# A change to a kernel

A Trainium2 kernel in raw Bass. Each change is traced through the code before it is run; then its result is given, and at the end why.

## The reference

~~~python
import jax, jax.numpy as jnp
from jax import lax
import numpy as np
D_MODEL = 1024
BATCH = 1
SEQ = 1024
DEPTH = 1
N_META = 16
BLOCK = 128
META_PAD = BLOCK - N_META
CONV_CH = 256
CONV_K = 31
POOL_CH = 256
POOL_WINDOWS = (2, 4, 8, 16)
POOL_GROUPS = 4
POOL_GC = POOL_CH // POOL_GROUPS
POOL_OUT = D_MODEL // POOL_GROUPS
ATT_HEADS = 4
HEAD_DIM = 128
ATT_W = ATT_HEADS * HEAD_DIM
N_BRANCH = 3
D_IN = 2 * CONV_CH + POOL_CH + 3 * ATT_W + N_BRANCH * D_MODEL
D_FF = 3 * D_MODEL
FFN_K = 3
EPS = 1e-6
kernel_name = "hybrid_conv_pool_stickbreak_gated"
def rms_norm(x, g):
    x32 = x.astype(jnp.float32)
    y = x32 * lax.rsqrt(jnp.mean(x32 * x32, axis=-1, keepdims=True) + EPS)
    return y.astype(x.dtype) * g
def layer_norm(x, g, b):
    x32 = x.astype(jnp.float32)
    mu = jnp.mean(x32, axis=-1, keepdims=True)
    xc = x32 - mu
    y = xc * lax.rsqrt(jnp.mean(xc * xc, axis=-1, keepdims=True) + EPS)
    return y.astype(x.dtype) * g + b
def causal_dwconv(x, w, b):
    k, c = w.shape
    y = lax.conv_general_dilated(
        x, w[:, None, :].astype(x.dtype), window_strides=(1,), padding=[(k - 1, 0)],
        dimension_numbers=("NWC", "WIO", "NWC"), feature_group_count=c)
    return y + b
def conv_module(u, dw_w, dw_b, ln_g, ln_b, w_out, b_out):
    a, gate = jnp.split(u, 2, axis=-1)
    h = a * jax.nn.sigmoid(gate)
    h = causal_dwconv(h, dw_w, dw_b)
    h = layer_norm(h, ln_g, ln_b)
    h = jax.nn.silu(h)
    return h @ w_out + b_out
def pool_mixer(p, w_grp, scale):
    b, l, _ = p.shape
    p32 = p.astype(jnp.float32)
    csum = jnp.cumsum(p32, axis=1)
    pos = jnp.arange(l, dtype=jnp.float32)[:, None]
    groups = []
    for g, w in enumerate(POOL_WINDOWS):
        sl = slice(g * POOL_GC, (g + 1) * POOL_GC)
        cg = csum[..., sl]
        lag = jnp.pad(cg, ((0, 0), (w, 0), (0, 0)))[:, :l]
        mean = (cg - lag) / jnp.minimum(pos + 1.0, float(w))
        groups.append(mean - p32[..., sl])
    pooled = jnp.stack(groups, axis=2).astype(p.dtype)
    y = jnp.einsum("blgc,gcd->blgd", pooled, w_grp).reshape(b, l, D_MODEL)
    return y * scale
def stick_breaking_attention(q, k, v):
    b, l, h, dh = q.shape
    pad = ((0, 0), (META_PAD, 0), (0, 0), (0, 0))
    qp = jnp.pad(q.astype(jnp.float32) * (HEAD_DIM ** -0.5), pad).transpose(0, 2, 1, 3)
    kp = jnp.pad(k.astype(jnp.float32), pad).transpose(0, 2, 1, 3)
    vp = jnp.pad(v.astype(jnp.float32), pad).transpose(0, 2, 1, 3)
    lp = l + META_PAD
    n_blocks = lp // BLOCK
    tri = jnp.asarray(np.tril(np.ones((BLOCK, BLOCK), np.float32), -1))
    outs = []
    for i in range(n_blocks):
        nk = i + 1
        kl = nk * BLOCK
        qb = qp[:, :, i * BLOCK:(i + 1) * BLOCK]
        z = jnp.einsum("bhqd,bhkd->bhqk", qb, kp[:, :, :kl])
        qpos = i * BLOCK + jnp.arange(BLOCK)
        kpos = jnp.arange(kl)
        valid = (kpos[None, :] < qpos[:, None]) & (kpos[None, :] >= META_PAD)
        log_keep = jnp.where(valid, jax.nn.log_sigmoid(-z), 0.0)
        lk = log_keep.reshape(b, h, BLOCK, nk, BLOCK)
        within = jnp.einsum("bhqnj,js->bhqns", lk, tri)
        blk_sum = jnp.sum(lk, axis=-1)
        blk_tri = jnp.asarray(np.tril(np.ones((nk, nk), np.float32), -1))
        later = jnp.einsum("bhqm,mn->bhqn", blk_sum, blk_tri)
        log_keep_after = (within + later[..., None]).reshape(b, h, BLOCK, kl)
        a = jnp.where(valid, jnp.exp(z + log_keep + log_keep_after), 0.0)
        outs.append(jnp.einsum("bhqk,bhkd->bhqd", a, vp[:, :, :kl]))
    out = jnp.concatenate(outs, axis=2)
    out = out.transpose(0, 2, 1, 3).reshape(b, lp, h * dh)[:, META_PAD:]
    return out.astype(q.dtype)
def gated_conv_mlp(x, w_up, dw_w, dw_b, w_down):
    u = x @ w_up
    u = causal_dwconv(u, dw_w, dw_b)
    gate, val = jnp.split(u, 2, axis=-1)
    return (jax.nn.gelu(gate) * val) @ w_down
def _w(key, shape, fan_in):
    return jax.random.normal(key, shape, jnp.float32) * (fan_in ** -0.5)
def setup_inputs(seed: int = 0) -> dict:
    key = jax.random.key(seed)
    ks = jax.random.split(key, 24)
    L = DEPTH
    return {
        "x": jax.random.normal(ks[0], (BATCH, SEQ, D_MODEL), jnp.float32),
        "meta": jax.random.normal(ks[1], (N_META, D_MODEL), jnp.float32),
        "norm1": 1.0 + 0.02 * jax.random.normal(ks[2], (L, D_MODEL), jnp.float32),
        "w_in": _w(ks[3], (L, D_MODEL, D_IN), D_MODEL),
        "conv_dw_w": _w(ks[4], (L, CONV_K, CONV_CH), CONV_K),
        "conv_dw_b": 0.02 * jax.random.normal(ks[5], (L, CONV_CH), jnp.float32),
        "conv_ln_g": 1.0 + 0.02 * jax.random.normal(ks[6], (L, CONV_CH), jnp.float32),
        "conv_ln_b": 0.02 * jax.random.normal(ks[7], (L, CONV_CH), jnp.float32),
        "w_conv_out": _w(ks[8], (L, CONV_CH, D_MODEL), CONV_CH),
        "b_conv_out": 0.02 * jax.random.normal(ks[9], (L, D_MODEL), jnp.float32),
        "w_pool_grp": _w(ks[10], (L, POOL_GROUPS, POOL_GC, POOL_OUT), POOL_GC),
        "pool_scale": 1.0 + 0.02 * jax.random.normal(ks[11], (L, D_MODEL), jnp.float32),
        "w_attn_out": _w(ks[12], (L, ATT_W, D_MODEL), ATT_W),
        "w_o": _w(ks[13], (L, D_MODEL, D_MODEL), D_MODEL),
        "norm2": 1.0 + 0.02 * jax.random.normal(ks[14], (L, D_MODEL), jnp.float32),
        "w_up": _w(ks[15], (L, D_MODEL, 2 * D_FF), D_MODEL),
        "ffn_dw_w": _w(ks[16], (L, FFN_K, 2 * D_FF), FFN_K),
        "ffn_dw_b": 0.02 * jax.random.normal(ks[17], (L, 2 * D_FF), jnp.float32),
        "w_down": _w(ks[18], (L, D_FF, D_MODEL), D_FF),
        "final_norm": 1.0 + 0.02 * jax.random.normal(ks[19], (D_MODEL,), jnp.float32),
    }
def reference(x, meta, norm1, w_in, conv_dw_w, conv_dw_b, conv_ln_g, conv_ln_b, w_conv_out, b_conv_out,
              w_pool_grp, pool_scale, w_attn_out, w_o, norm2, w_up, ffn_dw_w, ffn_dw_b, w_down, final_norm):
    b = x.shape[0]
    h = jnp.concatenate([jnp.broadcast_to(meta[None].astype(x.dtype), (b, N_META, D_MODEL)), x], axis=1)
    l = h.shape[1]
    splits = [2 * CONV_CH, 2 * CONV_CH + POOL_CH, 2 * CONV_CH + POOL_CH + ATT_W,
              2 * CONV_CH + POOL_CH + 2 * ATT_W, 2 * CONV_CH + POOL_CH + 3 * ATT_W]
    for i in range(DEPTH):
        hn = rms_norm(h, norm1[i])
        proj = hn @ w_in[i]
        u_conv, u_pool, q, k, v, gates = jnp.split(proj, splits, axis=-1)
        y_a = conv_module(u_conv, conv_dw_w[i], conv_dw_b[i], conv_ln_g[i], conv_ln_b[i],
                          w_conv_out[i], b_conv_out[i])
        y_b = pool_mixer(u_pool, w_pool_grp[i], pool_scale[i])
        att = stick_breaking_attention(q.reshape(b, l, ATT_HEADS, HEAD_DIM),
                                       k.reshape(b, l, ATT_HEADS, HEAD_DIM),
                                       v.reshape(b, l, ATT_HEADS, HEAD_DIM))
        y_c = att @ w_attn_out[i]
        g = jax.nn.sigmoid(gates).reshape(b, l, N_BRANCH, D_MODEL)
        mixed = g[:, :, 0] * y_a + g[:, :, 1] * y_b + g[:, :, 2] * y_c
        h = h + mixed @ w_o[i]
        h = h + gated_conv_mlp(rms_norm(h, norm2[i]), w_up[i], ffn_dw_w[i], ffn_dw_b[i], w_down[i])
    return rms_norm(h, final_norm)[:, N_META:]
_drawn_inputs = setup_inputs
def setup_inputs(seed=0):
    import zlib
    import numpy as np
    out = dict(_drawn_inputs(seed))
    spreads = {}
    factors = {'norm1': 3.889,
     'conv_dw_b': 23.767,
     'conv_ln_g': 60.136,
     'conv_ln_b': 64.0,
     'b_conv_out': 46.184,
     'pool_scale': 6.392,
     'norm2': 13.122,
     'ffn_dw_b': 12.816,
     'final_norm': 8.053}
    for name, (base, spread) in spreads.items():
        noise = np.random.default_rng([zlib.crc32(name.encode()), seed]).standard_normal(out[name].shape)
        drawn = base * np.exp(spread * noise) if base else spread * noise
        out[name] = __import__('jax').numpy.asarray(drawn.astype(out[name].dtype))
    for name, factor in factors.items():
        out[name] = (out[name] * factor).astype(out[name].dtype)
    return out
~~~

## The kernel

This version passes the check below. Parts that the changes do not touch are left out, as marked.

~~~python
import concourse.bass as bass
from concourse import mybir
from contextlib import ExitStack
def hybrid_trunk_kernel(nc, x, meta, norm1, w_in, conv_dw_w, conv_dw_b, conv_ln_g, conv_ln_b, w_conv_out,
                        b_conv_out, w_pool_grp, pool_scale, w_attn_out, w_o, norm2, w_up, ffn_dw_w,
                        ffn_dw_b, w_down, final_norm, out):
    f32, f32r = mybir.dt.float32, mybir.dt.float32r
    ALU, ACT = mybir.AluOpType, mybir.ActivationFunctionType
    COPY = ACT.Copy
    P = 128
    SEQ, DM = x.shape[1], x.shape[2]
    NMETA = meta.shape[0]
    T = NMETA + SEQ
    KC = DM // P
    NT = -(-T // P)
    TP = NT * P
    REST = T - (NT - 1) * P
    TAPS, CONV = conv_dw_w.shape[1], conv_dw_w.shape[2]
    CC = CONV // P
    GRPS, GC, GOUT = w_pool_grp.shape[1:]
    POOLC = GRPS * GC
    WINDOWS = (2, 4, 8, 16)
    ATTW = w_attn_out.shape[1]
    DH = P
    HEADS = ATTW // DH
    FF = w_down.shape[1]
    FC = FF // P
    FTAPS = ffn_dw_w.shape[1]
    EPS = 1e-6
    SCALE = float(DH) ** -0.5
# ... lines 31 to 37 stand in the diff
    TILES = [(i, n) for i in range(T // QW) for n in reversed(range((QW * (i + 1) - 2) // P + 1))]
    LAST = [n == 0 for _, n in TILES]
    FIRST = [k == 0 or TILES[k - 1][0] != TILES[k][0] for k in range(len(TILES))]
    MASKED = [P * n + P - 1 >= QW * i for i, n in TILES]
    NS = len(TILES)
    STEPS = NS * HEADS
# ... lines 44 to 51 stand in the diff
    C_CW = C_CB + 3 * CC
    C_FW = C_CW + TAPS * CC
    C_FB = C_FW + FTAPS * 2 * FC
    NCOL = C_FB + 2 * FC
    SLOT_Q0 = 2 * CC
    SLOT_ATT = SLOT_Q0 + 3
    SLOT_MIX = SLOT_ATT + 3 * (HEADS - 1) + POOLC // P
    SLOT_OUT = SLOT_MIX + 4 * KC
    SLOT_FFN = SLOT_OUT + KC
    HALF_SLOTS = 6 + KC // 2
    SLOT_END = SLOT_FFN + 2 * FC + FC // 3 * (KC // 2)
    UNIT_Q0 = NU * SLOT_Q0
    UNIT_ATT = UNIT_Q0 + 3 * NU
# ... lines 65 to 109 left out
    with ctx:
# ... lines 111 to 126 left out
        stat = take("stat", [P, 4 * NT])
# ... lines 128 to 137 left out
        R = base[0]
        U, UP = T * B, TP * B
        assert R + 20 * T * B <= nc.sbuf_usable_end, (R, nc.sbuf_usable_end)
        xn = place("xn", [P, NT, DM], f32, R)
# ... lines 142 to 149 left out
        v_hi = place("v_hi", [P, NT, DH], f32r, R_V)
        v_lo = place("v_lo", [P, NT, DH], f32r, R_V + UP)
# ... lines 152 to 186 left out
        x_again = place("x_again", [P, NT - 1, DM], f32, ATT)
        h2 = place("h2", [P, KC, T], f32, R)
        x_last = place("x_last", [P, DM], f32, R + 8 * U)
# ... lines 190 to 204 left out
        psum = ctx.enter_context(nc.psum_tensor("psum", [P, 8, 512], f32))
        PZ, PU, PO = [3, 4], [5, 6], 7
        def sem(name):
            return ctx.enter_context(nc.semaphore(name))
        x_in = [sem(f"x_in{g}") for g in range(3)]
# ... lines 210 to 215 left out
        ident_set = sem("ident_set")
# ... lines 217 to 233 left out
        hn_done = sem("hn_done")
        w_hi_done = sem("w_hi_done")
        w_lo_done = sem("w_lo_done")
        unit_done = sem("unit_done")
        act_freed = sem("act_freed")
        dve_freed = sem("dve_freed")
# ... lines 240 to 300 left out
        def unit_bank(j):
            return j % NU
        @block.sync
        def _(sp_eng):
            e = sp_eng
            def load(n, src, dst, again=0):
                if not (isinstance(n, int) and n < 2):
                    e.wait_ge(w_lo_done, n - 1)
                e.dma_start(dst, src).then_inc(raw_in[again], 16)
            def at_col(value):
                if isinstance(value, int):
                    return value
                return e.snap(value)
            def w_tile(w, col, width=P):
                return w[0].rearrange("(k p) n -> p k n", p=P)[:, :, bass.ds(col, width)]
            def full(s):
                return raw[s][:, :, :]
            first = NMETA
# ... lines 319 to 329 stand in the diff
                load(2 * c + 1, w_tile(w_in, CONV + c * P), full(1), 1)
            for j, col in enumerate((COL_V, COL_K, COL_Q)):
                n = SLOT_Q0 + j
                load(n, w_tile(w_in, col), full(n % 2), n % 2)
            for h in range(HEADS):
                cs = [c + (h + 1) * DH for c in (COL_V, COL_K, COL_Q)] if h < HEADS - 1 else \
                     [COL_POOL + c * P for c in range(POOLC // P)]
                for j, col in enumerate(cs):
                    n = slot_att(h, j)
                    load(n, w_tile(w_in, col), full(n % 2), n % 2)
            def load_gate(c, br):
                col = at_col(c * P + (COL_GATE + br * DM))
                e.wait_ge(w_lo_done, c * 4 + (SLOT_MIX + br - 1))
# ... lines 343 to 357 left out
            e.wait_ge(unit_done, UNIT_OUT)
# ... lines 359 to 361 left out
            e.dma_start(x_again[:, 1:NT - 1, :],
                        x[0, a:a + (NT - 2) * P, :].rearrange("(i p) d -> p i d", p=P)).then_inc(x_again_in, 16)
            e.dma_start(x_last[0:REST, :], x[0, SEQ - REST:SEQ, :]).then_inc(x_again_in, 16)
# ... lines 365 to 391 left out
                e.wait_ge(stored[s], 16 * len(range(s, SEQ // P, 3)))
        @block.gpsimd
        def _(e):
            def split_lo(n):
                s = n % 2
                e.wait_ge(w_hi_done, n + 1)
                e.tensor_tensor(wl[s][:, :, :], raw[s][:, :, :], wh[s][:, :, :].bitcast(f32), ALU.subtract)\
                    .then_inc(w_lo_done, 1)
            def split_lo_at(s, n, tiles=KC):
                e.wait_ge(w_hi_done, n + 1)
                e.tensor_tensor(wl[s][:, 0:tiles, :], raw[s][:, 0:tiles, :], wh[s][:, 0:tiles, :].bitcast(f32),
                                ALU.subtract).then_inc(w_lo_done, 1)
# ... lines 404 to 410 stand in the diff
            e.wait_ge(masks32_set, 1)
            e.affine_select(out=mask32[:, 0, :], in_=mask32[:, 0, :], compare_op=ALU.is_ge, fill=0.0, base=0,
                            pattern=[[-1, P]], channel_multiplier=1).then_inc(masks32_set, 1)
            e.affine_select(out=mask32[:, 1, :], in_=mask32[:, 1, :], compare_op=ALU.is_gt, fill=0.0, base=0,
                            pattern=[[1, P]], channel_multiplier=-1).then_inc(masks32_set, 1)
            e.memset(glu[:, :, 0:TAPS - 1], 0.0).then_inc(glu_pad_set, 1)
            e.iota(inv_cnt[:, :, :], pattern=[[0, CC], [1, LEFT]], base=1, channel_multiplier=0,
                   allow_small_or_imprecise_dtypes=True).then_inc(cnt_set, 1)
            split_lo(0)
            split_lo(1)
            e.wait_ge(xt_done, KC * len(GROUPS))
            for s in range(2):
# ... lines 423 to 435 left out
            def lo_pieces(t):
                for n, piece in split_pieces(t, 2, len(PIECES)):
# ... lines 438 to 441 left out
                    if piece == len(PIECES) - 1:
                        ins.then_inc(w_lo_done, 1)
# ... lines 444 to 488 left out
        def _(e):
            raw_count = [0, 0]
            def split_hi(n, tiles=KC, dmas=1):
                s = n % 2
                raw_count[s] += 16 * dmas
                e.wait_ge(raw_in[s], raw_count[s])
                if n >= 2:
                    e.wait_ge(unit_done, slot_left(n - 2))
                e.activation(wh[s][:, 0:tiles, :], raw[s][:, 0:tiles, :], COPY).then_inc(w_hi_done, 1)
            def split_hi_at(s, left, raw_value, tiles=KC):
                e.wait_ge(raw_in[s], raw_value)
                e.wait_ge(unit_done, left)
                e.activation(wh[s][:, 0:tiles, :], raw[s][:, 0:tiles, :], COPY).then_inc(w_hi_done, 1)
            def rows_in(slot, at, count, src):
                e.dma_start(rows[at:at + count, slot, :], src).then_inc(params_in, 16)
            n_params = 0
            for at, p in ((C_N1, norm1), (C_N2, norm2), (C_BC, b_conv_out), (C_PS, pool_scale)):
                rows_in(0, at, KC, p[0].rearrange("(k p) -> k p", p=P))
                n_params += 1
            for at, p in ((C_CB, conv_dw_b), (C_LG, conv_ln_g), (C_LB, conv_ln_b)):
                rows_in(0, at, CC, p[0].rearrange("(k p) -> k p", p=P))
                n_params += 1
            rows_in(0, C_CW, TAPS * CC, conv_dw_w[0].rearrange("t (k p) -> (t k) p", p=P))
            fw = ffn_dw_w[0].rearrange("t (k p) -> (t k) p", p=P)
            rows_in(1, 0, P, fw[0:P, :])
# ... lines 514 to 520 stand in the diff
                        e.wait_ge(cols_set, 1)
                    e.wait_ge(xt_done, n + 1)
                    e.activation(hn_hi[:, k, c0:c0 + cn], psum[:, 3 + n % 4, 0:cn], COPY,
# ... lines 524 to 539 stand in the diff
            split_hi(1)
            for g in range(3):
                if g < 2:
                    token_stats(g + 1)
                hn_hi_group(g)
# ... lines 545 to 556 stand in the diff
                e.wait_ge(unit_done, u + 1)
                e.activation(dst[:, t0:t0 + tw], psum[:, unit_bank(u), 0:tw], COPY, scale=scale)\
                    .then_inc(evac_hi, 1)
            seen_masks = [0]
            def log_of(t):
                b_ = soft[t % 2]
                e.wait_ge(z_copied, t + 1)
                if MASKED[t % NS]:
                    seen_masks[0] += 1
                    e.wait_ge(z_masked, seen_masks[0])
                if t >= 2:
                    e.wait_ge(sp_done, t - 1)
# ... lines 569 to 573 left out
            def copy_z(t):
# ... lines 575 to 577 left out
                e.activation(zs[t % 3][:, :], psum[:, PZ[t % 2], 0:QW], COPY).then_inc(z_copied, 1)
            for j in range(2):
# ... lines 580 to 582 left out
                split_hi(SLOT_Q0 + j + 2)
# ... lines 584 to 589 left out
            def v_hi_group(h, g):
                u = unit_att(h) + g
                i0, ni = VGROUPS[g]
                e.wait_ge(unit_done, u + 1)
                e.activation(v_hi[:, i0:i0 + ni, :],
                             psum[:, unit_bank(u), 0:ni * P].rearrange("p (n d) -> p n d", d=DH), COPY)\
                    .then_inc(evac_hi, 1)
            def hi_pieces(t):
                for n, piece in split_pieces(t, 0, 2):
                    s, half = n % 2, KC // 2
                    if piece == 0:
                        raw_count[s] += 16
                        e.wait_ge(raw_in[s], raw_count[s])
                        e.wait_ge(unit_done, slot_left(n - 2))
# ... lines 604 to 609 left out
            split_hi(SLOT_Q0 + 4)
# ... lines 611 to 636 left out
            def gate_evac(c, j):
                t0, tw = THIRD[j % NU]
                u = c * (6 * NU) + (UNIT_MIX + j)
                e.wait_ge(unit_done, u + 1)
                e.activation(gate[:, j // NU, t0:t0 + tw], psum[:, unit_bank(j), 0:tw], ACT.Sigmoid)\
                    .then_inc(act_freed, 1)
            def splits_mix(c, which):
# ... lines 644 to 646 left out
                if which == 1:
                    e.wait_ge(raw_in[1], c * 48 + (RAW_MIX[1] + 32))
                    e.wait_ge(unit_done, left)
# ... lines 650 to 658 left out
            def load_branch_tiles(c):
                e.wait_ge(w_lo_done, c * 4 + (SLOT_MIX + 2))
# ... lines 661 to 665 left out
            for tt, (t0, tw) in enumerate(THIRD):
# ... lines 667 to 671 left out
            for tt, (t0, tw) in enumerate(THIRD):
                e.wait_ge(var_done, tt + 1)
                e.activation(std_cv[:, t0:t0 + tw], psum[:, (PU[1], PO, PZ[0])[tt], 0:tw], ACT.Sqrt,
# ... lines 675 to 699 left out
            e.wait_ge(unit_done, UNIT_OUT)
            for tt, (t0, tw) in enumerate(THIRD):
                e.wait_ge(mix_done, NU * (KC - 1) + tt + 1)
                for k in range(0, KC, KC // 2):
                    e.activation(mix_hi[:, k:k + KC // 2, t0:t0 + tw], mixed[:, k:k + KC // 2, t0:t0 + tw], COPY)\
                        .then_inc(mix_hi_done, 1)
            raw_count[0] = RAW_MIX[0] + 32 * KC
            raw_count[1] = RAW_MIX[1] + 48 * KC
            order = [(m, tt) for tt in range(NU) for m in range(2)]
            def h2_copy(i, m, tt):
                t0, tw = THIRD[tt]
                e.wait_ge(unit_done, UNIT_OUT + i + 1)
                if i == 0:
# ... lines 713 to 719 stand in the diff
                        e.wait_ge(ssum_done, m - 1)
                    dst = sq_sum if m == 0 else sq_h
                    e.activation(dst[:, c0:c0 + cn], h2[:, m, c0:c0 + cn], ACT.Square).then_inc(sqh_done, 1)
            for i, (m, tt) in enumerate(order):
                h2_copy(i, m, tt)
            split_hi(SLOT_OUT + 2)
            split_hi(SLOT_OUT + 3)
            for m in range(2, KC):
                for tt in range(NU):
                    h2_copy(NU * m + tt, m, tt)
                split_hi(SLOT_OUT + m + 2)
                if m == 2:
# ... lines 732 to 738 stand in the diff
                for k in range(KC):
                    n = q * KC + k
                    e.wait_ge(scaled_done, n + 1)
                    e.activation(hn_hi[:, k, c0:c0 + cn], scaled[n % 2][:, 0:cn], COPY,
                                 scale=cols[:, C_N2 + k:C_N2 + k + 1]).then_inc(hn2_hi_done, 1)
            RAW_FFN = list(raw_count)
            def up_tile(ch, e6, which, u):
                j = ch + which * FC
                tile_n = 2 * ch + which
                if not isinstance(ch, int) or tile_n >= 2:
                    e.wait_ge(conv_done, tile_n - 1)
                if (not isinstance(ch, int) or ch >= 2) and which == 0:
# ... lines 751 to 754 left out
                for tt, (t0, tw) in enumerate(THIRD):
                    e.wait_ge(unit_done, u + (tt + 1))
# ... lines 757 to 766 left out
            def half_body(it6, half, chunks, total_it, last=False):
# ... lines 768 to 778 left out
                for m in range(KC // 2):
# ... lines 780 to 782 left out
                    tiles = 6 if s + 2 < count else KC
                    split_hi_at(s % 2, u0 + (2 * NU * chunks + 2 * NU * (m + 1)), r0[s % 2] + 16 * (s // 2 + 1), tiles)
# ... lines 785 to 794 left out
            def std_out(i):
                e.wait_ge(mso_done, i + 1)
                e.activation(stat[:, NT + i:NT + i + 1], stat[:, NT + i:NT + i + 1], ACT.Sqrt).then_inc(stdo_done, 1)
            for i in range(SEQ // P):
                e.wait_ge(ht_done, i + 1)
                if i >= 2:
                    e.wait_ge(sso_done, i - 1)
                e.activation(sq_out[i % 2][:, :].rearrange("p (a n) -> p a n", a=2), psum[:, 2 * (i % 4):2 * (i % 4) + 2, :],
                             ACT.Square, accum_out=stat[:, i:i + 1]).then_inc(sso_done, 1)
                if i >= 1:
                    std_out(i - 1)
            std_out(SEQ // P - 1)
        @block.vector
        def _(e):
            e.wait_ge(masks32_set, 3)
            e.tensor_copy(neg_tri[:, :], mask32[:, 0, :]).then_inc(masks_set, 1)
            e.tensor_copy(neg_rest[:, :], mask32[:, 1, :]).then_inc(masks_set, 1)
            e.wait_ge(cols_t, 3)
# ... lines 813 to 830 stand in the diff
                    e.scalar_tensor_tensor(out=hn_lo[:, k, c0:c0 + cn], in0=psum[:, 3 + n % 4, 0:cn],
                                           scalar=cols[:, C_N1 + k:C_N1 + k + 1],
                                           in1=hn_hi[:, k, c0:c0 + cn].bitcast(f32),
                                           op0=ALU.mult, op1=ALU.subtract).then_inc(hn_done, 1)
            norm_group(0)
            for g in range(3):
                if g < 2:
                    norm_group(g + 1)
                hn_lo_group(g)
            def glu_third(c, tt):
                t0, tw = THIRD[tt]
                n = NU * c + tt
                e.wait_ge(sig_done, n + 1)
                e.tensor_tensor(glu[:, c, TAPS - 1 + t0:TAPS - 1 + t0 + tw], psum[:, unit_bank(2 * n), 0:tw],
                                sig[n % 2][:, 0:tw], ALU.mult).then_inc(dve_freed, 2)
            def conv_tap(i):
# ... lines 847 to 850 left out
                if tap == 0:
                    e.wait_ge(dve_freed, 2 * NU * (c + 1))
# ... lines 853 to 873 left out
            def qk_lo(u, dst, hi, tt, scale):
                t0, tw = THIRD[tt]
                hi_seen[0] += 1
                e.wait_ge(evac_hi, hi_seen[0])
                e.scalar_tensor_tensor(out=dst[:, t0:t0 + tw], in0=psum[:, unit_bank(u), 0:tw], scalar=scale,
                                       in1=hi[:, t0:t0 + tw].bitcast(f32), op0=ALU.mult, op1=ALU.subtract)\
                    .then_inc(dve_freed, 1)
            def copy_unit(u, dst):
                e.wait_ge(unit_done, u + 1)
                e.tensor_copy(dst, psum[:, unit_bank(u), 0:dst.shape[-1]]).then_inc(dve_freed, 1)
# ... lines 884 to 895 left out
            for j in range(3):
                for tt, (t0, tw) in enumerate(THIRD):
# ... lines 898 to 906 left out
            def v_lo_group(h, g):
                u = unit_att(h) + g
                i0, ni = VGROUPS[g]
                hi_seen[0] += 1
                e.wait_ge(evac_hi, hi_seen[0])
                e.tensor_tensor(v_lo[:, i0:i0 + ni, :],
                                psum[:, unit_bank(u), 0:ni * P].rearrange("p (n d) -> p n d", d=DH),
                                v_hi[:, i0:i0 + ni, :].bitcast(f32), ALU.subtract).then_inc(dve_freed, 1)
            v_lo_group(0, 0)
            v_lo_group(0, 1)
            for h in range(HEADS):
                for idx in range(NS):
# ... lines 919 to 933 left out
                    for f in fill_ended(h, idx):
                        u = unit_att(h) + NU + f
                        t0, tw = THIRD[f % NU]
# ... lines 937 to 957 left out
            for tt, (t0, tw) in enumerate(THIRD):
                e.wait_ge(mu_done, tt + 1)
                for cc in range(CC):
                    e.scalar_tensor_tensor(out=cv[:, cc, t0:t0 + tw], in0=psum[:, (PZ[0], PZ[1], PU[0])[tt], 0:tw],
# ... lines 962 to 999 left out
            for tt, (t0, tw) in enumerate(THIRD):
# ... lines 1001 to 1009 left out
            def mix_chunk(c):
                bc = cols[:, bass.ds(c + C_BC, 1)]
                ps = cols[:, bass.ds(c + C_PS, 1)]
                for tt, (t0, tw) in enumerate(THIRD):
# ... lines 1014 to 1017 left out
                    e.wait_ge(unit_done, u + 1)
                    e.tensor_tensor(g2, psum[:, 0, 0:tw], g2, ALU.mult).then_inc(dve_freed, 1)
                    e.wait_ge(unit_done, u + 2)
                    e.scalar_tensor_tensor(out=g1, in0=psum[:, 1, 0:tw], scalar=ps, in1=g1,
                                           op0=ALU.mult, op1=ALU.mult).then_inc(dve_freed, 1)
                    e.wait_ge(dve_freed, c * (3 * NU) + (DVE_MIX + 3 * tt + 2))
                    e.tensor_tensor(g1, g1, g2, ALU.add).then_inc(mix_chain, 1)
                    e.wait_ge(unit_done, u + 3)
                    e.scalar_tensor_tensor(out=g0, in0=psum[:, 2, 0:tw], scalar=bc, in1=g0,
                                           op0=ALU.add, op1=ALU.mult).then_inc(dve_freed, 1)
                    e.wait_ge(dve_freed, c * (3 * NU) + (DVE_MIX + 3 * tt + 3))
                    e.wait_ge(mix_chain, c * NU + (tt + 1))
                    e.tensor_tensor(mixed[:, bass.ds(c, 1), t0:t0 + tw].rearrange("p a n -> p (a n)"), g0, g1, ALU.add)\
                        .then_inc(mix_done, 1)
            with e.Fori(0, KC) as c:
                mix_chunk(c)
            for tt, (t0, tw) in enumerate(THIRD):
                for b_, k in enumerate(range(0, KC, KC // 2)):
                    e.wait_ge(mix_hi_done, 2 * tt + b_ + 1)
                    e.tensor_tensor(mix_lo[:, k:k + KC // 2, t0:t0 + tw], mixed[:, k:k + KC // 2, t0:t0 + tw],
# ... lines 1038 to 1044 stand in the diff
                    e.tensor_tensor(h2[:, m, c0:c0 + cn], h2[:, m, c0:c0 + cn], psum[:, PZ[0] + n % 5, 0:cn], ALU.add)\
                        .then_inc(res_done, 1)
                if m >= 2:
                    mm = m - 1
                    e.wait_ge(sqh_done, mm + 1)
# ... lines 1050 to 1062 stand in the diff
                def lo_of(n):
                    k = n % KC
                    e.wait_ge(hn2_hi_done, n + 1)
                    e.scalar_tensor_tensor(out=hn_lo[:, k, c0:c0 + cn], in0=scaled[n % 2][:, 0:cn],
                                           scalar=cols[:, C_N2 + k:C_N2 + k + 1],
                                           in1=hn_hi[:, k, c0:c0 + cn].bitcast(f32),
                                           op0=ALU.mult, op1=ALU.subtract).then_inc(hn2_done, 1)
                for k in range(KC):
                    n = q * KC + k
                    if n >= 2:
                        e.wait_ge(hn2_done, n - 1)
                    e.tensor_tensor(scaled[n % 2][:, 0:cn], h2[:, k, c0:c0 + cn], rstd2[:, c0:c0 + cn], ALU.mult)\
# ... lines 1075 to 1103 left out
            def down(u, m):
                for tt, (t0, tw) in enumerate(THIRD):
                    e.wait_ge(unit_done, u + (NU * m + tt + 1))
                    e.tensor_tensor(h2[:, m, t0:t0 + tw], h2[:, m, t0:t0 + tw], psum[:, NU * (m % 2) + tt, 0:tw],
                                    ALU.add).then_inc(dve_freed, 1)
# ... lines 1109 to 1133 left out
            def finish(i):
                e.wait_ge(stdo_done, i + 1)
                e.reciprocal(stat[:, NT + i:NT + i + 1], stat[:, NT + i:NT + i + 1]).then_inc(rstdo_done, 1)
# ... lines 1137 to 1141 left out
                e.scalar_tensor_tensor(out=y_out[i % 3][:, :].rearrange("p (a n) -> p a n", a=2),
                                       in0=psum[:, 2 * (i % 4):2 * (i % 4) + 2, :], scalar=stat[:, NT + i:NT + i + 1],
                                       in1=final_g[:, :].rearrange("p (a n) -> p a n", a=2),
                                       op0=ALU.mult, op1=ALU.mult).then_inc(y_done, 1)
            for i in range(SEQ // P):
                e.wait_ge(sso_done, i + 1)
                e.tensor_scalar(stat[:, NT + i:NT + i + 1], stat[:, i:i + 1], 1.0 / DM, EPS, ALU.mult, ALU.add)\
# ... lines 1149 to 1153 left out
        def _(e):
            def passes(dst, w_pair, r_pair, start, stop):
                (a_h, a_l), (r_h, r_l) = w_pair, r_pair
                e.matmul(dst, a_h, r_h, start=start, stop=False)
                e.matmul(dst, a_h, r_l, start=False, stop=False)
                return e.matmul(dst, a_l, r_h, start=False, stop=stop)
            def tiles(s, ks, rhs, tt, bank, j0=0, ks_rhs=None):
                t0, tw = THIRD[tt]
                for k in ks:
                    last = passes(psum[:, bank, 0:tw], (wh[s][:, k, :], wl[s][:, k, :]),
                                  (rhs[0][:, k, t0:t0 + tw], rhs[1][:, k, t0:t0 + tw]),
                                  start=k == 0, stop=k == KC - 1)
# ... lines 1166 to 1178 stand in the diff
                    if n >= 4:
                        e.wait_ge(hn_done, n - 3)
                    for i in range(i0, i0 + ni):
                        r = P if i < NT - 1 else REST
# ... lines 1183 to 1200 stand in the diff
                    e.wait_ge(w_lo_done, SLOT_Q0 + j + 1)
                e.wait_ge(dve_freed, u - NU + 1)
                last = tiles((SLOT_Q0 + j) % 2, range(KC), hn, tt, unit_bank(u))
                last.then_inc(unit_done, 1)
            for j in range(2):
                for tt in range(NU):
                    head0_unit(j, tt)
            def scores(t):
                h, (i, n) = t // NS, TILES[t % NS]
                p_ = h % 2
                if t >= 2:
                    e.wait_ge(z_copied, t - 1)
                if t % NS == 0:
                    e.wait_ge(dve_freed, UNIT_Q0 + 2 * NU + 1 if h == 0 else unit_att(h))
                    e.wait_ge(kv_pads_set, 5)
                ks, qs = slice(n * P, (n + 1) * P), slice(i * QW, (i + 1) * QW)
                passes(psum[:, PZ[t % 2], 0:QW], (k_hi[p_][:, ks], k_lo[p_][:, ks]), (q_hi[p_][:, qs], q_lo[p_][:, qs]),
                       True, True).then_inc(z_done, 1)
            def weigh(t):
# ... lines 1220 to 1225 left out
                if t % NS == 0:
                    e.wait_ge(dve_freed, unit_att(t // NS) + NU)
                passes(psum[:, PO, 0:QW], (v_hi[:, n, :], v_lo[:, n, :]), (a_hi[t % 2][:, :], a_lo[t % 2][:, :]),
                       FIRST[t % NS], LAST[t % NS]).then_inc(o_mm, 1)
            def v_transposes(h, g):
                u = unit_att(h) + g
                i0, ni = VGROUPS[g]
                e.wait_ge(dve_freed, u - NU + 1)
                for i in range(i0, i0 + ni):
                    last = e.transpose(psum[:, unit_bank(u), (i - i0) * P:(i - i0 + 1) * P], vt[:, i * P:(i + 1) * P],
                                       ident[:, :])
                last.then_inc(unit_done, 1)
            def filler(h, idx):
                for n in range(fill_bound(h, idx), fill_bound(h, idx + 1)):
                    f, k = divmod(n, KC)
                    u, slot = unit_att(h) + NU + f, slot_att(h, f // NU)
                    if k == 0:
                        if f % NU == 0:
                            e.wait_ge(w_lo_done, slot + 1)
                        e.wait_ge(dve_freed, u - NU + 1)
                    last = tiles(slot % 2, [k], hn, f % NU, unit_bank(u))
                    if k == KC - 1:
                        last.then_inc(unit_done, 1)
# ... lines 1249 to 1281 left out
            def freed_in_mix(c, j):
                if j < NU or j >= 4 * NU:
                    e.wait_ge(dve_freed, c * (3 * NU) + (DVE_MIX + (j - NU + 1 if j < NU else j - 4 * NU + 1)))
                else:
                    e.wait_ge(act_freed, c * (3 * NU) + (j - NU + 1))
            def gate_unit(c, br, tt):
                n = c * 4 + (SLOT_MIX + br)
                j = NU * br + tt
                if tt == 0:
                    e.wait_ge(w_lo_done, n + 1)
                freed_in_mix(c, j)
                last = tiles(br % 2, range(KC), hn, tt, unit_bank(j))
                last.then_inc(unit_done, 1)
            def branch_units(c, first):
                n = c * 4 + (SLOT_MIX + 3)
                e.wait_ge(w_lo_done, n + 1)
                for tt, (t0, tw) in enumerate(THIRD):
# ... lines 1299 to 1304 left out
                    last.then_inc(unit_done, 1)
# ... lines 1306 to 1309 left out
                    last.then_inc(unit_done, 1)
# ... lines 1311 to 1314 left out
                    last.then_inc(unit_done, 1)
            e.wait_ge(conv_chain, 2 * TAPS * CC)
            for tt, (t0, tw) in enumerate(THIRD):
                for cc in range(CC):
                    last = e.matmul(psum[:, (PZ[0], PZ[1], PU[0])[tt], 0:tw], ones[:, :], cv[:, cc, t0:t0 + tw],
                                    start=cc == 0, stop=cc == CC - 1)
                last.then_inc(mu_done, 1)
            for tt, (t0, tw) in enumerate(THIRD):
# ... lines 1323 to 1326 left out
                for cc in range(CC):
                    last = e.matmul(psum[:, (PU[1], PO, PZ[0])[tt], 0:tw], ones[:, :], sq_cv[:, cc, 0:tw],
# ... lines 1329 to 1341 left out
            def out_unit(i, m, tt):
# ... lines 1343 to 1346 left out
                if i < NU:
                    e.wait_ge(dve_freed, DVE_FFN - NU + i + 1)
                else:
                    e.wait_ge(act_freed, ACT_OUT + i - NU + 1)
                e.wait_ge(w_lo_done, n + 1)
                last = tiles(m % 2, range(KC), (mix_hi, mix_lo), tt, unit_bank(i))
                last.then_inc(unit_done, 1)
            def x_transposes(m):
                for g, (i0, ni) in enumerate(GROUPS):
                    n = NU * m + g
                    if n >= 5:
                        e.wait_ge(res_done, n - 4)
                    for i in range(i0, i0 + ni):
                        if i < NT - 1:
# ... lines 1361 to 1367 stand in the diff
            for tt in range(NU):
                for m in range(2):
                    out_unit(i, m, tt)
                    i += 1
            e.wait_ge(x_again_in, 64)
            x_transposes(0)
            x_transposes(1)
            for m in range(2, KC):
                for tt in range(NU):
# ... lines 1377 to 1383 stand in the diff
                    .then_inc(ss2_done, 1)
            def up_tile(n, s, ups, downs):
                e.wait_ge(w_lo_done, n + s + 1)
                for tt in range(NU):
                    if s < 2:
                        e.wait_ge(dve_freed, downs + (NU * (s - 2) + tt + 1))
                    else:
                        e.wait_ge(act_freed, ups + (NU * (s - 2) + tt + 1))
                    last = tiles(s % 2, range(KC), hn, tt, NU * (s % 2) + tt)
                    last.then_inc(unit_done, 1)
            def half_body(it, half, chunks):
                n0 = it * (2 * HALF_SLOTS) + (SLOT_FFN + 2 + half * HALF_SLOTS)
# ... lines 1396 to 1400 left out
                for m in range(KC):
                    s = (m // 2) % 2
                    if m % 2 == 0:
                        e.wait_ge(w_lo_done, n0 + (2 * chunks + m // 2 + 1))
                    for tt, (t0, tw) in enumerate(THIRD):
                        if m < 2:
                            e.wait_ge(act_freed, ups + (NU * (2 * chunks - 2 + m) + tt + 1))
                        else:
                            e.wait_ge(dve_freed, dns + (NU * (m - 2) + tt + 1))
# ... lines 1410 to 1414 left out
                        last.then_inc(unit_done, 1)
            for which in range(2):
                n = SLOT_FFN + which
                e.wait_ge(w_lo_done, n + 1)
                for tt in range(NU):
# ... lines 1420 to 1423 left out
                    last = tiles(which, range(KC), hn, tt, NU * which + tt)
                    last.then_inc(unit_done, 1)
# ... lines 1426 to 1430 left out
            e.wait_ge(dve_freed, DVE_FFN + HALF_DOWN * (FC // 3))
# ... lines 1432 to 1457 left out
~~~

## The check

Each version is built for the chip and then run in the instruction-level simulator with its race detector on. The run must end, and the outputs must be finite and agree with the reference within bounds. A version can fail by a data race, a semaphore race, a deadlock, NaN or inf, wrong values, a read of memory that it has not written, or a refusal by the build. The simulator fills memory that was never written with NaN and refuses most reads of bytes that still belong to an earlier tile.

## Change 1, to the kernel above

~~~diff
--- before.py
+++ after.py
@@ -31,7 +31,8 @@
     COL_POOL = 2 * CONV
     COL_Q = COL_POOL + POOLC
     COL_K, COL_V, COL_GATE = COL_Q + ATTW, COL_Q + 2 * ATTW, COL_Q + 3 * ATTW
-    THIRD = [(0, 352), (352, 344), (696, 344)]
+    GROUPS = [(i, 3) for i in range(0, NT, 3)]
+    THIRD = [(i * P, min(ni * P, T - i * P)) for i, ni in GROUPS]
     NU = len(THIRD)
     TW = THIRD[0][1]
     QW = T // 4
@@ -44,8 +45,6 @@
     MASKED_Z = -1e30
     FILL_STEPS = NS - 3
     VGROUPS = [(i, 3) for i in reversed(range(0, NT, 3))]
-    GROUPS = [(0, 4), (4, 4), (8, 1)]
-    SPAN = [(0, 512), (512, 512), (1024, T - 1024)]
     C_N1, C_N2, C_BC, C_PS = 0, KC, 2 * KC, 3 * KC
     C_CB = 4 * KC
     C_LG, C_LB = C_CB + CC, C_CB + 2 * CC
@@ -319,11 +318,13 @@
             e.dma_start(xn[0:first, 0, :], meta).then_inc(x_in[0], 16)
             e.dma_start(xn[first:P, 0, :], x[0, 0:P - first, :]).then_inc(x_in[0], 16)
             a = P - first
-            e.dma_start(xn[:, 1:4, :], x[0, a:a + 3 * P, :].rearrange("(i p) d -> p i d", p=P)).then_inc(x_in[0], 16)
+            e.dma_start(xn[:, 1:3, :], x[0, a:a + 2 * P, :].rearrange("(i p) d -> p i d", p=P)).then_inc(x_in[0], 16)
             load(0, w_tile(w_in, 0), full(0), 0)
             load(1, w_tile(w_in, CONV), full(1), 1)
-            b = a + 3 * P
-            e.dma_start(xn[:, 4:8, :], x[0, b:b + 4 * P, :].rearrange("(i p) d -> p i d", p=P)).then_inc(x_in[1], 16)
+            for g in (1, 2):
+                b, n_whole = a + (3 * g - 1) * P, min(3, NT - 1 - 3 * g)
+                e.dma_start(xn[:, 3 * g:3 * g + n_whole, :],
+                            x[0, b:b + n_whole * P, :].rearrange("(i p) d -> p i d", p=P)).then_inc(x_in[g], 16)
             e.dma_start(xn[0:REST, NT - 1, :], x[0, SEQ - REST:SEQ, :]).then_inc(x_in[2], 16)
             for c in range(1, CC):
                 load(2 * c, w_tile(w_in, c * P), full(0), 0)
@@ -404,7 +405,8 @@
             e.memset(ident[:, :], 0.0).then_inc(ident_set, 1)
             e.memset(ones[:, :], 1.0).then_inc(ident_set, 1)
             e.memset(eps[:, :], EPS).then_inc(ident_set, 1)
-            e.wait_ge(ident_set, 3)
+            e.memset(stat[:, :], 1.0).then_inc(ident_set, 1)
+            e.wait_ge(ident_set, 4)
             e.affine_select(out=ident[:, :], in_=ident[:, :], compare_op=ALU.not_equal, fill=1.0, base=0,
                             pattern=[[-1, P]], channel_multiplier=1).then_inc(ident_set, 1)
             e.memset(mask32[:, :, :], -1.0).then_inc(masks32_set, 1)
@@ -514,7 +516,7 @@
             rows_in(2, 0, FTAPS * 2 * FC - P, fw[P:FTAPS * 2 * FC, :])
             rows_in(2, FTAPS * 2 * FC - P, 2 * FC, ffn_dw_b[0].rearrange("(k p) -> k p", p=P))
             def hn_hi_group(g):
-                c0, cn = SPAN[g]
+                c0, cn = THIRD[g]
                 for k in range(KC):
                     n = g * KC + k
                     if n == 0:
@@ -524,16 +526,17 @@
                                  scale=cols[:, C_N1 + k:C_N1 + k + 1]).then_inc(hn_hi_done, 1)
             def token_stats(g):
                 i0, ni = GROUPS[g]
-                e.wait_ge(x_in[g], (48, 16, 16)[g])
+                e.wait_ge(x_in[g], (48, 16, 32)[g])
                 for i in range(i0, i0 + ni):
                     r = P if i < NT - 1 else REST
+                    if i == 0:
+                        e.wait_ge(ident_set, 4)
                     if i >= 2:
                         e.wait_ge(x_ss, i - 1)
                     e.activation(junk[i % 2][0:r, :], xn[0:r, i, :], ACT.Square, accum_out=stat[0:r, i:i + 1])\
                         .then_inc(x_ss, 1)
-                r = P if i0 < NT - 1 else REST
                 e.wait_ge(x_ms, g + 1)
-                e.activation(stat[0:r, NT + i0:NT + i0 + ni], stat[0:r, NT + i0:NT + i0 + ni], ACT.Sqrt)\
+                e.activation(stat[:, NT + i0:NT + i0 + ni], stat[:, NT + i0:NT + i0 + ni], ACT.Sqrt)\
                     .then_inc(x_std, 1)
             token_stats(0)
             split_hi(0)
@@ -545,12 +548,13 @@
             for c in range(CC):
                 for tt, (t0, tw) in enumerate(THIRD):
                     n = NU * c + tt
+                    if tt == NU - 1:
+                        split_hi(2 * c + 2)
                     e.wait_ge(unit_done, 2 * n + 2)
                     if n >= 2:
                         e.wait_ge(dve_freed, 2 * (n - 1))
                     e.activation(sig[n % 2][:, 0:tw], psum[:, unit_bank(2 * n + 1), 0:tw], ACT.Sigmoid)\
                         .then_inc(sig_done, 1)
-                split_hi(2 * c + 2)
                 split_hi(2 * c + 3)
             def qk_hi(u, dst, tt, scale):
                 t0, tw = THIRD[tt]
@@ -713,7 +717,7 @@
                     e.wait_ge(mix_split, 2 * NU)
                 e.activation(h2[:, m, t0:t0 + tw], psum[:, unit_bank(i), 0:tw], COPY).then_inc(act_freed, 1)
             def square_h(m):
-                spans = [(0, T)] if m < KC - 1 else SPAN
+                spans = [(0, T)] if m < KC - 1 else THIRD
                 for q, (c0, cn) in enumerate(spans):
                     e.wait_ge(res_done, NU * m + (NU if m < KC - 1 else q + 1))
                     if m >= 2 and q == 0:
@@ -732,7 +736,7 @@
                     square_h(0)
                 square_h(m - 1)
             square_h(KC - 1)
-            for q, (c0, cn) in enumerate(SPAN):
+            for q, (c0, cn) in enumerate(THIRD):
                 e.wait_ge(ss2_done, q + 1)
                 e.activation(rstd2[:, c0:c0 + cn], psum[:, PZ[0] + q, 0:cn], ACT.Sqrt, scale=1.0 / DM,
                              bias=eps[:, :]).then_inc(std2_done, 1)
@@ -813,18 +817,18 @@
             e.tensor_copy(cols[:, :], psum[:, PO, 0:NCOL]).then_inc(cols_set, 1)
             def norm_group(g):
                 i0, ni = GROUPS[g]
-                r = P if i0 < NT - 1 else REST
-                s_in, s_out = stat[0:r, i0:i0 + ni], stat[0:r, NT + i0:NT + i0 + ni]
+                s_in, s_out = stat[:, i0:i0 + ni], stat[:, NT + i0:NT + i0 + ni]
                 e.wait_ge(x_ss, i0 + ni)
                 e.tensor_scalar(s_out, s_in, 1.0 / DM, EPS, ALU.mult, ALU.add).then_inc(x_ms, 1)
                 e.wait_ge(x_std, g + 1)
                 e.reciprocal(s_out, s_out).then_inc(x_rstd, 1)
                 e.wait_ge(x_rstd, g + 1)
                 for i in range(i0, i0 + ni):
+                    r = P if i < NT - 1 else REST
                     e.tensor_scalar(xn[0:r, i, :], xn[0:r, i, :], stat[0:r, NT + i:NT + i + 1], None, ALU.mult)\
                         .then_inc(xn_done, 1)
             def hn_lo_group(g):
-                c0, cn = SPAN[g]
+                c0, cn = THIRD[g]
                 for k in range(KC):
                     n = g * KC + k
                     e.wait_ge(hn_hi_done, n + 1)
@@ -1038,7 +1042,7 @@
                                     mix_hi[:, k:k + KC // 2, t0:t0 + tw].bitcast(f32), ALU.subtract)\
                         .then_inc(mix_split, 1)
             for m in range(KC):
-                for g, (c0, cn) in enumerate(SPAN):
+                for g, (c0, cn) in enumerate(THIRD):
                     n = NU * m + g
                     e.wait_ge(xt2_done, n + 1)
                     e.wait_ge(act_freed, ACT_OUT + (2 * NU if m < 2 else NU * (m + 1)))
@@ -1050,13 +1054,13 @@
                     if mm >= 2:
                         e.wait_ge(ssum_done, mm - 1)
                     e.tensor_tensor(sq_sum[:, :], sq_sum[:, :], sq_h[:, :], ALU.add).then_inc(ssum_done, 1)
-            for q, (c0, cn) in enumerate(SPAN):
+            for q, (c0, cn) in enumerate(THIRD):
                 e.wait_ge(sqh_done, KC - 1 + q + 1)
                 if q == 0:
                     e.wait_ge(ssum_done, KC - 2)
                 e.tensor_tensor(sq_sum[:, c0:c0 + cn], sq_sum[:, c0:c0 + cn], sq_h[:, c0:c0 + cn], ALU.add)\
                     .then_inc(ssum_done, 1)
-            for q, (c0, cn) in enumerate(SPAN):
+            for q, (c0, cn) in enumerate(THIRD):
                 e.wait_ge(std2_done, q + 1)
                 e.reciprocal(rstd2[:, c0:c0 + cn], rstd2[:, c0:c0 + cn]).then_inc(rstd2_done, 1)
                 e.wait_ge(rstd2_done, q + 1)
@@ -1166,13 +1170,14 @@
                 return last
             hn = (hn_hi, hn_lo)
             e.wait_ge(params_in, 16 * 11)
-            e.wait_ge(ident_set, 4)
+            e.wait_ge(ident_set, 5)
             at = 0
             for slot, count in ((0, C_FW), (1, P), (2, NCOL - C_FW - P)):
                 e.transpose(psum[:, PO, at:at + count], rows[0:count, slot, :], ident[0:count, 0:count])\
                     .then_inc(cols_t, 1)
                 at += count
-            for g, (i0, ni) in enumerate(GROUPS):
+            def xn_transposes(g):
+                i0, ni = GROUPS[g]
                 e.wait_ge(xn_done, i0 + ni)
                 for k in range(KC):
                     n = g * KC + k
@@ -1183,18 +1188,26 @@
                         last = e.transpose(psum[:, 3 + n % 4, (i - i0) * P:(i - i0) * P + r],
                                            xn[0:r, i, k * P:(k + 1) * P], ident[0:r, 0:r])
                     last.then_inc(xt_done, 1)
-            for c in range(CC):
+            def conv_units(c, tt):
+                if c == 0:
+                    e.wait_ge(hn_done, KC * (tt + 1))
+                for s in range(2):
+                    u = 2 * NU * c + 2 * tt + s
+                    if tt == 0:
+                        e.wait_ge(w_lo_done, 2 * c + s + 1)
+                    if u >= NU:
+                        e.wait_ge(dve_freed, u - NU + 1)
+                    last = tiles(s, range(KC), hn, tt, unit_bank(u))
+                    last.then_inc(unit_done, 1)
+            xn_transposes(0)
+            xn_transposes(1)
+            conv_units(0, 0)
+            xn_transposes(2)
+            for tt in range(1, NU):
+                conv_units(0, tt)
+            for c in range(1, CC):
                 for tt in range(NU):
-                    if c == 0:
-                        e.wait_ge(hn_done, KC * (tt + 1))
-                    for s in range(2):
-                        u = 2 * NU * c + 2 * tt + s
-                        if tt == 0:
-                            e.wait_ge(w_lo_done, 2 * c + s + 1)
-                        if u >= NU:
-                            e.wait_ge(dve_freed, u - NU + 1)
-                        last = tiles(s, range(KC), hn, tt, unit_bank(u))
-                        last.then_inc(unit_done, 1)
+                    conv_units(c, tt)
             def head0_unit(j, tt):
                 u = UNIT_Q0 + NU * j + tt
                 if tt == 0:
@@ -1361,7 +1374,7 @@
                             last = e.transpose(psum[:, PZ[0] + n % 5, (i - i0) * P:(i - i0 + 1) * P],
                                                x_again[:, i, m * P:(m + 1) * P], ident[:, :])
                         else:
-                            last = e.transpose(psum[:, PZ[0] + n % 5, 0:REST], x_last[0:REST, m * P:(m + 1) * P],
+                            last = e.transpose(psum[:, PZ[0] + n % 5, (i - i0) * P:(i - i0) * P + REST], x_last[0:REST, m * P:(m + 1) * P],
                                                ident[0:REST, 0:REST])
                     last.then_inc(xt2_done, 1)
             i = 0
@@ -1377,7 +1390,7 @@
                     out_unit(i, m, tt)
                     i += 1
                 x_transposes(m)
-            for q, (c0, cn) in enumerate(SPAN):
+            for q, (c0, cn) in enumerate(THIRD):
                 e.wait_ge(ssum_done, KC - 2 + q + 1)
                 e.wait_ge(res_done, NU * KC)
                 e.matmul(psum[:, PZ[0] + q, 0:cn], ones[:, :], sq_sum[:, c0:c0 + cn], start=True, stop=True)\
~~~

### Trace

1. The hunks, in order.
- Constants: `THIRD` becomes tile-aligned, `GROUPS` becomes three groups of three, `SPAN` goes. `TW` follows `THIRD[0][1]`.
- SP: `xn` loads are regrouped over `x_in[0..2]`.
- Pool: `stat` memset, one more `ident_set` increment.
- ACT: `hn_hi_group` spans, `token_stats` waits and full-height Sqrt, and `split_hi(2 * c + 2)` moved ahead of the last sigmoid.
- ACT: `square_h` and the second-norm spans.
- DVE: `norm_group` full height, `hn_lo_group`, residual, sum and second-norm spans.
- PE: `ident_set` 5, `xn_transposes` as a function, `conv_units(0, 0)` before the third transpose group, the `x_last` column offset, and the `ss2` spans.

2. Numbers. T = 1040, NT = 9, REST = 16, KC = 8, QW = 260. `GROUPS` = (0,3),(3,3),(6,3). `THIRD` = (0,384),(384,384),(768,272), because min(384, 1040-768) = 272. NU is 3, as before. The thirds tile 0..1040 exactly. The widest PSUM use of a third is 384 fp32 = 1536 bytes, inside a 2 KiB bank. `len(GROUPS)` stays 3, so Pool's `xt_done` target stays 24.

3. Loads. With a = 112, the first block takes meta plus x rows 0..111. `xn[:, 1:3]` takes rows 112..367. For g=1, b = 112+256 = 368, n_whole = min(3,5) = 3: tiles 3..5, rows 368..751. For g=2, b = 112+640 = 752, n_whole = min(3,2) = 2: tiles 6,7, rows 752..1007. The tail takes 1008..1023 into tile 8. The counts are 48, 16 and 32, matching `(48, 16, 32)[g]`. Each semaphore is awaited only at its full total, so no partial DMA count can satisfy a wait.

4. `stat`. Do the full-height reads meet unwritten rows? Column 8 is written by accum only in rows 0..15, while `norm_group(2)` reads `stat[:, 6:9]`. Rows 16..127 hold 1.0 from the memset. ACT executes `e.wait_ge(ident_set, 4)` before its first accum write. The only increments before the affine_select are the four memsets, and the affine_select itself waits for 4, so 4 means all four have landed. DVE waits on `x_ss` 3, 6, 9, posted by ACT after that wait, which orders memset before DVE reads and writes. The dead rows become 1/1024+1e-6, then a root and a reciprocal, all finite. Columns NT+8 are written full height by DVE before ACT's Sqrt (`x_ms`), then `x_std` guards the reciprocal and `x_rstd` the scaling. `xn` is scaled with r = 16 for i = 8, so its unwritten rows stay unread.

5. `ident_set` on PE: 4 memsets plus the affine_select = 5, and PE waits 5. The transposes therefore see a finished identity. This closes.

6. Transposes. Group g, chunk k gives n = 8g+k into bank 3+n%4. For g=2 the columns are 0:128, 128:256 and 256:272, and both readers take 0:272. Reuse: n=4 waits `hn_done` 1, n=16 waits 13, n=23 waits 20. ACT reads first, and DVE reads after `hn_hi_done`, so the two never meet in a bank at one n. `hn_done` comes after both reads.

7. Does the moved `conv_units(0, 0)` deadlock? It waits `hn_done` 8 and `w_lo_done` 1, 2. `hn_done` 8 needs `hn_lo_group(0)`, which follows `norm_group(1)`; that needs `token_stats(1)`, fed by `x_in[1]`. `hn_hi_group(0)` needs `xt_done` 1..8, already issued. `xn_transposes(1)` before it needs `hn_done` up to 12: `hn_lo_group(1)` follows `norm_group(2)`, which needs `token_stats(2)` and `x_in[2]`, and of PE only transposes already issued. `w_lo_done` 2 comes from `split_lo(0)` and `split_lo(1)`, standing before Pool's `xt_done` 24 wait and after `split_hi(0)`, `split_hi(1)`. `xn_transposes(2)` then waits `hn_done` 13..20, produced from already issued transposes plus its own first ones. There is no cycle.

8. Does it expose memory placed over `xn`? Units 0 and 1 write banks 0 and 1 only, away from 3..6 and from 7. ACT's `sig` and DVE's `glu` writes follow their own `hn_hi_group(2)` and `hn_lo_group(2)` in program order, and those need all 24 transposes. Pool's later work waits `xt_done` 24. This closes.

9. The moved `split_hi(2)`. ACT now does sigmoids 0 and 1, then waits `raw_in[0]` and `unit_done >= slot_left(0)`. The last reader of slot 0 is unit u=4, so the true value is 5. Unit 4 needs `dve_freed` 2 (glu 0, sigmoid 0). Even a value of 6 is reachable: unit 5 needs `dve_freed` 3, and glu 1 makes it 4 after sigmoid 1. `load(2)` needs `w_lo_done` 1. For c=1 the last slot-0 reader is u=10, needing `dve_freed` 8 from glu 3; unit 11 needs 9, from glu 4 and sigmoid 4. No deadlock. Previously the sigmoid's `unit_done` 6 or 12 shielded this write; now only `slot_left` does. Its body is left out.

10. Attention. The V blocks use `VGROUPS`, unchanged. Queries 0:260 lie in third 0 under both splits, 260:520 ends in third 1, and 520:780 in third 2. `scores(0)` waits UNIT_Q0+7, meaning Q third 0 is written; 260 < 384. Dependence on thirds is therefore unchanged at each query block. The later waits stand in omitted lines.

11. Residual. `x_transposes` for i=8 now writes 256:272, matching its position in group 2; DVE reads 0:272. Banks 3+n%5 keep the guard `res_done` n-4. `h2` is complete before the add through `act_freed`, which for m<2 is ACT_OUT+6, otherwise ACT_OUT+3(m+1).

12. Squares. For m=7, span q waits `res_done` 21+q+1, exactly the matching add. `sq_sum` waits `sqh_done` 8+q, and PE waits `ssum_done` 7+q. The `ss2` banks 3,4,5 wait `res_done` 24, so every residual reader has finished. `scaled` shrinks from 512 to at most 384 used columns. Up units at third tt need only span tt now, which is weaker than before.

13. Space. `TW` grows 352 to 384, 128 bytes per fp32 row of any buffer sized by it. Those placements are left out, so no total can be formed.

14. Weighing. No printed line gives a certain fault. The riskiest access is the early overwrite of `wh[0]` by `split_hi(2)`, closed by `e.wait_ge(unit_done, slot_left(n - 2))` provided that count is exact. The full-height `stat` read is closed by the memset and the `ident_set` 4 wait. Residual doubt lies in `slot_left` and in omitted placements that depend on `TW`. The forecast is a pass.

Verdict before the run: it passes the check (chance of passing: 83 in 100).

### Result

The version passed the check.

## Why change 1 passed

A near version gave wrong values:

~~~text
output 0 (1, 1024, 1024): relative error 6.695e-02 (under 2e-2 is asked for); farthest at (0, 1012, 30): 4.601142406463623 for -25.507400512695312
~~~

From that version to this one:

~~~diff
--- before.py
+++ after.py
@@ -1375,5 +1375,5 @@
                                                x_again[:, i, m * P:(m + 1) * P], ident[:, :])
                         else:
-                            last = e.transpose(psum[:, PZ[0] + n % 5, 0:REST], x_last[0:REST, m * P:(m + 1) * P],
+                            last = e.transpose(psum[:, PZ[0] + n % 5, (i - i0) * P:(i - i0) * P + REST], x_last[0:REST, m * P:(m + 1) * P],
                                                ident[0:REST, 0:REST])
                     last.then_inc(xt2_done, 1)
~~~

The change most easily breaks at tile 8 in the second residual transpose. With REST = 16, `GROUPS` now holds tile 8 as third member of (6, 3), so its place in the PSUM bank is columns 256:272. In the original, tile 8 stood alone in its group, so `0:REST` was right there.

The line that holds is `psum[:, PZ[0] + n % 5, (i - i0) * P:(i - i0) * P + REST]`, with (8 - 6) * 128 = 256. DVE then adds `psum[:, PZ[0] + n % 5, 0:cn]` with cn = 272 onto `h2` from column 768.

The near version wrote `0:REST`. The tail of x overwrote the first 16 columns of tile 6, and columns 256:272 kept older finite values. By the code, tokens 768..783 and 1024..1039 got wrong residuals: output rows 752..767 and 1008..1023. The message's farthest element, row 1012, is token 1028, inside the second range. Stale but written PSUM likely explains wrong values instead of a refused read of memory that it has not written: for n = 5, bank 3 still held the full 384 columns of n = 0.

The deciding rule comes from the code: writer and reader must use the same column for a tile. The semaphores order both versions alike. The passing version on a chip: not run.

The trace in hindsight. The forecast was right. Step 11 decided it: the `x_last` write at 256:272 matches DVE's 0:272 read. Step 14 nevertheless ranked the early `split_hi(2)` as riskiest, while the near run shows the column offset to be a real trap. Step 9 left the body of `slot_left` open, step 10 the later attention waits, and step 13 the placements sized by `TW`; step 12's remark on the up units rested on left-out waits. The pass settles these for the simulator only.

To carry over. When tiles are regrouped so that a formerly lone partial tile joins others in a bank, check that each write of it, including its special-case branch, uses its offset in the group and not column 0.
